# A change to a kernel

A Trainium2 kernel in raw Bass for eight cores. Each change is traced through the code before it is run; then its result is given, and at the end why.

## The inputs

From the reference program:

~~~python
D_MODEL = 1024
BATCH = 8
SEQ = 2048
DEPTH = 1
PLE_DIM = 256
D_FF = 2816
CONV_CH = 512
CONV_K = 3
SSM_WIDTH = 512
SSM_GROUP = 16
SSM_GROUPS = SSM_WIDTH // SSM_GROUP
SSM_STATE = 64
ALPHA = (2.0 * DEPTH) ** 0.25
BETA = (8.0 * DEPTH) ** -0.25
LN_EPS = 1e-5
IN_COLS = 3 * CONV_CH + SSM_WIDTH + 2 * D_MODEL
def setup_inputs(seed: int = 0) -> dict:
    key = jax.random.key(seed)
    ks = jax.random.split(key, 40)
    f32 = jnp.float32
    nrm = lambda k, shape, s: (jax.random.normal(k, shape, f32) * s)
    L = DEPTH
    def gain(k):
        return 1.0 + nrm(k, (L, D_MODEL), 0.01)
    def bias(k, n=D_MODEL):
        return nrm(k, (L, n), 0.01)
    n_idx = jnp.arange(SSM_STATE, dtype=f32)
    lam_re = -0.5 + nrm(ks[20], (L, SSM_GROUPS, SSM_STATE), 0.01)
    lam_im = math.pi * n_idx[None, None, :] + nrm(ks[21], (L, SSM_GROUPS, SSM_STATE), 0.01)
    log_step = jax.random.uniform(ks[22], (L, SSM_GROUPS), f32,
                                  math.log(0.001), math.log(0.1))
    return {
        "x": jax.random.normal(ks[0], (BATCH, SEQ, D_MODEL), f32),
        "p": jax.random.normal(ks[1], (DEPTH, BATCH, SEQ, PLE_DIM), f32),
        "ffn1_w_in": nrm(ks[2], (L, D_MODEL, 2 * D_FF), D_MODEL ** -0.5),
        "ffn1_w_out": nrm(ks[3], (L, D_FF, D_MODEL), BETA * D_FF ** -0.5),
        "ln1_g": gain(ks[4]),
        "ln1_b": bias(ks[5]),
        "mix_w_in": nrm(ks[6], (L, D_MODEL, IN_COLS), D_MODEL ** -0.5),
        "conv_w": nrm(ks[7], (L, CONV_K, CONV_CH), CONV_K ** -0.5),
        "conv_b": bias(ks[8], CONV_CH),
        "conv_w_out": nrm(ks[9], (L, CONV_CH, D_MODEL), BETA * CONV_CH ** -0.5),
        "ssm_lam_re": lam_re,
        "ssm_lam_im": lam_im,
        "ssm_log_step": log_step,
        "ssm_b_re": nrm(ks[23], (L, SSM_GROUPS, SSM_STATE, SSM_GROUP), (2.0 * SSM_GROUP) ** -0.5),
        "ssm_b_im": nrm(ks[24], (L, SSM_GROUPS, SSM_STATE, SSM_GROUP), (2.0 * SSM_GROUP) ** -0.5),
        "ssm_c_re": nrm(ks[25], (L, SSM_GROUPS, SSM_GROUP, SSM_STATE), (2.0 * SSM_STATE) ** -0.5),
        "ssm_c_im": nrm(ks[26], (L, SSM_GROUPS, SSM_GROUP, SSM_STATE), (2.0 * SSM_STATE) ** -0.5),
        "ssm_d": nrm(ks[27], (L, SSM_GROUPS, SSM_GROUP), 1.0),
        "ssm_w_glu": nrm(ks[28], (L, SSM_WIDTH, 2 * D_MODEL), BETA * SSM_WIDTH ** -0.5),
        "mix_w_out": nrm(ks[29], (L, D_MODEL, D_MODEL), BETA * D_MODEL ** -0.5),
        "ln2_g": gain(ks[10]),
        "ln2_b": bias(ks[11]),
        "ffn2_w_in": nrm(ks[12], (L, D_MODEL, 2 * D_FF), D_MODEL ** -0.5),
        "ffn2_w_out": nrm(ks[13], (L, D_FF, D_MODEL), BETA * D_FF ** -0.5),
        "ln3_g": gain(ks[14]),
        "ln3_b": bias(ks[15]),
        "ple_w_in": nrm(ks[16], (L, PLE_DIM, D_MODEL), BETA * PLE_DIM ** -0.5),
        "ple_w_gate": nrm(ks[17], (L, D_MODEL, D_MODEL), D_MODEL ** -0.5),
        "ln4_g": gain(ks[18]),
        "ln4_b": bias(ks[19]),
    }
~~~

## The kernel

This version passes the check below. Parts that the changes do not touch are left out, as marked.

~~~python
import math
from contextlib import ExitStack
import numpy as np
import concourse.bass as bass
import concourse.mybir as mybir
from concourse.bass_utils import run_bass_kernel_spmd
F32 = mybir.dt.float32
BF16 = mybir.dt.bfloat16
U8 = mybir.dt.uint8
AF = mybir.ActivationFunctionType
ALU = mybir.AluOpType
D = 1024
SEQ = 2048
DFF = 2816
NF = DFF // 128
NJ = NF // 2
PLE = 256
ALPHA = 2.0 ** 0.25
EPS = 1e-5
NCORES = 8
HOOK_J = 6
WCH = [(0, 6), (6, 12), (12, 17), (17, 22)]
KB = 1024
def chunk_of(k):
    return [i for i, (a, b) in enumerate(WCH) if a <= k < b][0]
def psum_order():
    out = []
    for m in range(2):
        for st in range(2):
            for j in range(NJ):
                for f in (2 * j, 2 * j + 1):
                    out += [("f", m, st, f, th) for th in range(2)]
                if m == 0 and st == 0 and j == HOOK_J:
                    out += [("pt", bk) for bk in range(8)]
                    out += [("tp", bk) for bk in range(8)]
            for s in range(9):
                if s < 8:
                    out.append(("o", m, st, s))
                if s > 0:
                    out += [("t", m, 1 + 2 * st, s - 1, kb) for kb in range(2)]
            if st == 0:
                out += [("cc", m, ct, th) for ct in range(4) for th in range(2)]
                out += [("su", m, s) for s in range(8)]
                out += [("cb", m, ct, th) for ct in range(4) for th in range(2)]
                out += [("ut", m, q) for q in range(8)]
                out += [("e", m, q) for q in range(8)]
                out += [("y", m, q) for q in range(8)]
                out += [("st", m, q) for q in range(4)]
                for ft in range(8):
                    for th in range(2):
                        out += [("mg", m, ft, th, i) for i in range(3)]
                for s in range(10):
                    if s < 8:
                        out.append(("mo", m, s))
                    if s > 1:
                        out += [("t", m, 2, s - 2, kb) for kb in range(2)]
        out += [("pl", m, s, hf) for s in range(8) for hf in range(2)]
    return out
PSN = {k: i for i, k in enumerate(psum_order())}
def weight_order():
    out = []
    for m in range(2):
        for st in range(2):
            out += [("f", m, st, j) for j in range(NJ)]
            if st == 0:
                out += [("cc", m, 0), ("cc", m, 1), ("su", m), ("cb", m)] + [("mg", m, ft) for ft in range(8)]
        out += [("pg", m, hf) for hf in range(2)]
    return out
WKEYS = weight_order()
WN = {k: i for i, k in enumerate(WKEYS)}
def last_use_of_weights(key):
# ... lines 72 to 78 left out
        return ("cb", key[1], 3, 1)
    if key[0] == "mg":
        return ("mg", key[1], key[2], 1, 2)
    return ("pl", key[1], 7, key[2])
def tile_no(m, ln, s):
    return (m * 4 + ln) * 8 + s
def build_program():
    nc = bass.Bass("TRN2", target_bir_lowering=False)
    es = ExitStack()
    def din(name, shape):
        return nc.dram_tensor(name, list(shape), F32, kind="ExternalInput").ap()
# ... lines 90 to 107 left out
    out_d = nc.dram_tensor("out", [SEQ, D], F32, kind="ExternalOutput").ap()
    OFF = {}
# ... lines 110 to 114 left out
    arena = es.enter_context(nc.sbuf_tensor("arena", [128, cur], U8))
    def view(off, dtype, shape):
        n = 1
        for s in shape:
            n *= s
        a = arena[:, off:off + n * (4 if dtype == F32 else 2)].bitcast(dtype)
        if len(shape) == 1:
            return a
        names = " ".join("d%d" % i for i in range(len(shape)))
        kw = {"d%d" % i: shape[i] for i in range(len(shape) - 1)}
        return a.rearrange("p (%s) -> p %s" % (names, names), **kw)
    mo = OFF["MISC"]
    def misc(shape, dtype=F32):
        nonlocal mo
        n = 1
        for s in shape:
            n *= s
        v = view(mo, dtype, shape)
        mo = (mo + n * (4 if dtype == F32 else 2) + 63) // 64 * 64
        return v
    R1o, R2o = OFF["R1"], OFF["R2"]
    X = view(OFF["X"], F32, [8, 1024])
    XT = view(OFF["XT"], BF16, [8, 1024])
    GB = view(OFF["GB"], F32, [2, 1024])
    H = view(R1o, BF16, [NF, 1024])
    WOUT = view(R2o, BF16, [NF, 1024])
    WS = [view(OFF["R3"] + 8 * KB * i, BF16, [4096]) for i in range(3)]
    WS8 = [w.rearrange("p (k c) -> p k c", k=8) for w in WS]
    TOEP = view(OFF["S5C"], BF16, [32, 128])
    PT = view(OFF["S5C"] + 8 * KB, BF16, [32, 2, 64])
    QT = view(OFF["S5C"] + 16 * KB, BF16, [32, 128])
    IDF = misc([128])
    IDB = misc([128], BF16)
    MASK4 = misc([512])
    CW = misc([4, 4])
    VH = misc([4, 8])
    SC = misc([16, 2])
    A1 = misc([16, 2])
    A2 = misc([16, 2])
    DSK = misc([32])
    LNS = [misc([4]) for _ in range(2)]
    LNA = [misc([4]) for _ in range(2)]
    HALFPI = misc([1])
    SM = misc([22, 16])
    PW16 = misc([2, 16, 16])
    A1C = misc([16, 2])
    A2C = misc([16, 2])
    PWF = misc([2, 16, 8])
    PWR = misc([2, 16, 8])
    TMPA = [misc([512]) for _ in range(2)]
    EPS4 = misc([1])
    EPS1 = misc([1])
    assert mo <= OFF["MISC"] + 16000
    GBs = view(OFF["GB"], F32, [6, 16, 16])
    PN = view(OFF["X"], F32, [16, 2, 128])
    QN = view(OFF["X"] + 16 * KB, F32, [16, 2, 128])
    PPB = view(OFF["X"] + 16 * KB, BF16, [16, 2, 128])
    TA = view(R1o + 32 * KB, F32, [16, 128])
    PPS = view(R1o + 32 * KB, BF16, [32, 128])
    TMASK = view(R1o + 40 * KB, F32, [512])
    TB = view(OFF["S5C"], F32, [16, 128])
    QB = view(OFF["S5C"], BF16, [16, 2, 128])
# ... lines 177 to 179 left out
    EE_ = view(R1o, F32, [16, 2, 128])
    SSTK = view(R1o, BF16, [32, 128])
    MG = view(R1o, BF16, [8, 1024])
    VV = view(R1o + 16 * KB, F32, [4, 8, 129])
    SS = view(R1o + 16 * KB, F32, [16, 2, 129])
    MT = [view(R1o + 16 * KB + 2 * KB * i, F32, [512]) for i in range(6)]
    CBZ = view(R1o + 33 * KB, BF16, [4, 1024])
# ... lines 187 to 189 left out
    UT = view(R2o, BF16, [32, 128])
    ST_ = view(R2o, BF16, [4, 1024])
    SBF = view(R2o + 8 * KB, BF16, [16, 2, 128])
    CB = view(R2o + 8 * KB, F32, [16, 2, 9])
    ZZ = view(R2o, F32, [4, 1024])
    STM = view(R2o + 16 * KB, BF16, [8, 512])
    WMO = view(R2o + 28 * KB, BF16, [8, 1024])
    WPI = view(R1o + 24 * KB, BF16, [2, 1024])
    PTT = view(R1o + 8 * KB, BF16, [2, 1024])
    EEt = [view(R1o + 12 * KB + 2 * KB * i, F32, [512]) for i in range(4)]
    EEp = [view(R1o + 12 * KB + 4 * KB * i, F32, [1024]) for i in range(2)]
    JUNK = view(R1o + 20 * KB, BF16, [1024])
    PSALL = es.enter_context(nc.psum_tensor("psall", [128, 4096], F32))
    def bank(key, h=0):
        b = 2 * (PSN[key] % 4) + h
        return PSALL[:, 512 * b:512 * b + 512]
    def pair(key):
        b = 2 * (PSN[key] % 4)
        return PSALL[:, 512 * b:512 * b + 1024]
    def sem(name):
        return es.enter_context(nc.semaphore(name))
    s_full = sem("psum_full")
# ... lines 212 to 214 left out
    s_gb = sem("gb_loaded")
# ... lines 216 to 229 left out
    s_a = sem("act_steps")
    s_sq = sem("square_done")
    s_var = sem("variance_done")
    s_z4 = sem("ple_sum_done")
    s_xn = sem("normalized")
    s_gm = sem("gain_done")
    s_y = sem("ln_done")
    s_ptan = sem("pro_act")
    s_ptdv = sem("pro_dve")
    s_tm = sem("mixer_tmp")
    s_scan = sem("scan_steps")
    s_sbf = sem("sbf_done")
    s_silu = sem("silu_done")
    s_sig = sem("sigmoid_done")
    s_conv = sem("conv_done")
    s_z0 = sem("conv_first_term")
    def full(eng, key):
        eng.wait_ge(s_full, PSN[key] + 1)
    def free(ins, key):
        ins.then_inc(s_free[PSN[key] % 4], 1)
    def wait_freed(eng, key):
        eng.wait_ge(s_free[PSN[key] % 4], PSN[key] // 4 + 1)
# ... lines 252 to 291 left out
    def pool_program(pool):
# ... lines 293 to 298 left out
        def slot_of(key):
# ... lines 300 to 302 left out
            return n % 3
        def load(key, src):
            i = slot_of(key)
            n = 3584 if key[0] == "mg" else 4096
            pool.dma_start(out=WS[i][:, 0:n], in_=src).then_inc(s_ws[i], 16)
        def load_wout(st, ci):
            a, b = WCH[ci]
            pool.dma_start(out=WOUT[:, a:b, :], in_=wo_d[st][:, a:b, :]).then_inc(s_wo[ci], 16)
        def load_xt(m, th):
            pool.dma_start(out=XT[:, :, th * 512:(th + 1) * 512],
                           in_=xt_d[m, th].rearrange("p (k c) -> p k c", k=8)).then_inc(s_xt[th], 16)
        def ln_pool(m, ln, s):
            n = tile_no(m, ln, s)
            if s == 0:
                pool.wait_ge(s_gb, 32 * (n // 8 + 1))
            pool.wait_ge(s_xn, n + 1)
            pool.tensor_tensor(X[:, s, :], X[:, s, :], GB[:, 0, :], ALU.mult).then_inc(s_gm, 1)
            pool.wait_ge(s_gm, n + 1)
            pool.tensor_tensor(X[:, s, :], X[:, s, :], GB[:, 1, :], ALU.add).then_inc(s_y, 1)
        load_xt(0, 0)
        load(("f", 0, 0, 0), wi_d[0][0])
        load_xt(0, 1)
        for j in (1, 2):
            load(("f", 0, 0, j), wi_d[0][j])
        for m in range(2):
            for st in range(2):
# ... lines 329 to 337 left out
                if st == 0:
                    for q in range(2):
                        load(("cc", m, q), mcc_d[q])
                    load(("su", m), msu_d)
                    for s in range(8):
                        ln_pool(m, 0, s)
                    full(pool, ("o", m, 0, 7))
                    pool.dma_start(out=WMO, in_=mwo_d).then_inc(s_wmo, 16)
                    load(("cb", m), mcb_d)
                    for ft in range(8):
                        load(("mg", m, ft), mmg_d[ft])
                    for j in range(3):
                        load(("f", m, 1, j), wi_d[1][j])
                    for s in range(8):
                        ln_pool(m, 1, s)
            for hf in range(2):
                load(("pg", m, hf), pwg_d[hf])
            if m == 0:
                load(("f", 1, 0, 0), wi_d[0][0])
            for s in range(8):
                ln_pool(m, 2, s)
            full(pool, ("o", m, 1, 7))
            pool.dma_start(out=PTT.rearrange("p k c -> p (k c)"), in_=pt_d[m]).then_inc(s_p, 16)
            pool.dma_start(out=WPI.rearrange("p k c -> p (k c)"), in_=pwi_d).then_inc(s_wpi, 16)
            for s in range(8):
                ln_pool(m, 3, s)
                if m == 0 and s % 4 == 3:
                    full(pool, ("pl", 0, s, 1))
                    load_xt(1, s // 4)
            if m == 0:
                for j in (1, 2):
                    load(("f", 1, 0, j), wi_d[0][j])
    def pe_program(pe):
        order = iter(psum_order())
        def take(key):
            assert next(order) == key, key
            n = PSN[key]
            if n >= 4:
                pe.wait_ge(s_free[n % 4], n // 4)
        def weights(key):
            i = WN[key] % 3
            pe.wait_ge(s_ws[i], 16 * (WN[key] // 3 + 1))
            return i
        def transposes(m, ln, s):
            for kb in range(2):
                take(("t", m, ln, s, kb))
                for kk in range(4):
                    k = 4 * kb + kk
                    ins = pe.transpose(bank(("t", m, ln, s, kb))[:, kk * 128:(kk + 1) * 128],
                                       X[:, s, k * 128:(k + 1) * 128], IDF)
                ins.then_inc(s_full, 1)
        def ffn(m, st):
            for j in range(NJ):
                w = WS8[weights(("f", m, st, j))]
                for fl in range(2):
                    for th in range(2):
                        key = ("f", m, st, 2 * j + fl, th)
                        if j == 0 and fl == 0 and st == 0:
                            pe.wait_ge(s_xt[th], 16 * (m + 1))
                        if j == 0 and fl == 0 and st == 1:
                            wait_freed(pe, ("t", m, 2, 4 * th + 3, 1))
                            wait_freed(pe, ("t", m, 2, 4 * th + 3, 0))
                        take(key)
                        for h in range(2):
                            for k in range(8):
                                ins = pe.matmul(bank(key, h), lhsT=w[:, k, 256 * h + fl * 128:256 * h + fl * 128 + 128],
                                                rhs=XT[:, k, th * 512:(th + 1) * 512], start=k == 0, stop=k == 7)
                        ins.then_inc(s_full, 1)
                if m == 0 and st == 0 and j == HOOK_J:
                    prologue()
            for s in range(9):
                if s < 8:
                    key = ("o", m, st, s)
                    take(key)
                    for h in range(2):
                        for k in range(NF):
                            if s % 4 == 0 and h == 0:
                                wait_freed(pe, ("f", m, st, k, s // 4))
                            if s == 0 and h == 0 and k in (0, 6, 12, 17):
                                pe.wait_ge(s_wo[chunk_of(k)], 16 * (2 * m + st + 1))
                            ins = pe.matmul(bank(key, h), lhsT=H[:, k, s * 128:(s + 1) * 128],
                                            rhs=WOUT[:, k, h * 512:(h + 1) * 512], start=k == 0, stop=k == NF - 1)
                    ins.then_inc(s_full, 1)
                if s > 0:
                    pe.wait_ge(s_y, tile_no(m, 2 * st, s - 1) + 1)
                    transposes(m, 1 + 2 * st, s - 1)
        def prologue():
            pe.wait_ge(s_ptdv, 1)
            for bk in range(8):
                take(("pt", bk))
                for i in range(4):
                    gp, ri = 2 * bk + i // 2, i % 2
                    ins = pe.transpose(bank(("pt", bk))[:, i * 128:(i + 1) * 128], PN[:, gp, ri, :], IDF)
                ins.then_inc(s_full, 1)
            pe.wait_ge(s_qt, 64)
            pe.wait_ge(s_pps, 64)
            for bk in range(8):
                take(("tp", bk))
                for gl in range(4):
                    g = 4 * bk + gl
                    ins = pe.matmul(bank(("tp", bk))[:, gl * 128:(gl + 1) * 128], lhsT=PPS[:, g, :], rhs=QT[:, g, :],
                                    start=True, stop=True)
                ins.then_inc(s_full, 1)
        def mixer(m):
            for ct in range(4):
                if ct % 2 == 0:
                    w = WS8[weights(("cc", m, ct // 2))]
                for th in range(2):
                    key = ("cc", m, ct, th)
                    if ct == 0:
                        wait_freed(pe, ("t", m, 1, 4 * th + 3, 0))
                        wait_freed(pe, ("t", m, 1, 4 * th + 3, 1))
                    take(key)
                    for h in range(2):
                        c0 = 256 * h + (ct % 2) * 128
                        for k in range(8):
                            ins = pe.matmul(bank(key, h), lhsT=w[:, k, c0:c0 + 128],
                                            rhs=XT[:, k, th * 512:(th + 1) * 512], start=k == 0, stop=k == 7)
                    ins.then_inc(s_full, 1)
            w = WS8[weights(("su", m))]
            for s in range(8):
# ... lines 459 to 538 left out
            for s in range(10):
                if s < 8:
# ... lines 541 to 544 left out
                    for h in range(2):
                        for k in range(8):
                            ins = pe.matmul(bank(key, h), lhsT=MG[:, k, s * 128:(s + 1) * 128],
                                            rhs=WMO[:, k, h * 512:(h + 1) * 512], start=k == 0, stop=k == 7)
                    ins.then_inc(s_full, 1)
                if s > 1:
                    pe.wait_ge(s_y, tile_no(m, 1, s - 2) + 1)
                    transposes(m, 2, s - 2)
        def ple(m):
            sl = [weights(("pg", m, 0)), weights(("pg", m, 1))]
            pe.wait_ge(s_p, 16 * (m + 1))
            pe.wait_ge(s_wpi, 16 * (m + 1))
            for s in range(8):
                for kb in range(2):
                    wait_freed(pe, ("t", m, 3, s, kb))
                for hf in range(2):
                    key = ("pl", m, s, hf)
                    take(key)
                    for kt in range(2):
                        pe.matmul(bank(key, 0), lhsT=PTT[:, kt, s * 128:(s + 1) * 128],
                                  rhs=WPI[:, kt, hf * 512:(hf + 1) * 512], start=kt == 0, stop=kt == 1)
                    for k in range(8):
                        ins = pe.matmul(bank(key, 1), lhsT=XT[:, k, s * 128:(s + 1) * 128],
                                        rhs=WS8[sl[hf]][:, k, :], start=k == 0, stop=k == 7)
                    ins.then_inc(s_full, 1)
        pe.wait_ge(s_idf, 2)
        pe.wait_ge(s_const, 2)
        for m in range(2):
            ffn(m, 0)
            mixer(m)
            ffn(m, 1)
            ple(m)
    def act_program(act):
        na = 0
        def evac_t(m, ln, s):
            key = ("t", m, ln, s, 0)
            full(act, key)
            free(act.activation(out=XT[:, 0:4, s * 128:(s + 1) * 128],
                                in_=bank(key).rearrange("p (a b) -> p a b", a=4), func=AF.Copy), key)
        def ln(m, l, s, src_key, epsap, junk):
            nonlocal na
            n = tile_no(m, l, s)
            sl = s % 2
            if src_key is None:
                act.wait_ge(s_z4, 8 * m + s + 1)
            else:
                wait_freed(act, src_key)
            act.activation(out=junk, in_=X[:, s, :], func=AF.Square, accum_out=LNA[sl][:, 0:1]).then_inc(s_sq, 1)
            act.wait_ge(s_var, n + 1)
            act.activation(out=LNA[sl][:, 1:2], in_=LNS[sl][:, 3:4], func=AF.Ln, bias=epsap).then_inc(s_a, 1)
            na += 1
            act.wait_ge(s_a, na)
            act.activation(out=LNA[sl][:, 2:3], in_=LNA[sl][:, 1:2], func=AF.Exp, scale=-0.5).then_inc(s_a, 1)
            na += 1
            act.wait_ge(s_a, na)
            act.activation(out=LNA[sl][:, 3:4], in_=LNS[sl][:, 1:2], func=AF.Identity,
                           scale=LNA[sl][:, 2:3]).then_inc(s_a, 1)
            na += 1
            act.wait_ge(s_a, na)
            act.activation(out=X[:, s, :], in_=X[:, s, :], func=AF.Identity, bias=LNA[sl][:, 3:4],
                           scale=LNA[sl][:, 2:3]).then_inc(s_xn, 1)
        def prologue_pe_part():
            for bk in range(8):
                key = ("pt", bk)
                full(act, key)
                for gpl in range(2):
                    gp = 2 * bk + gpl
                    ins = act.activation(out=PT[:, 2 * gp:2 * gp + 2, :, :],
                                         in_=bank(key)[:, gpl * 256:(gpl + 1) * 256].rearrange(
                                             "p (ri par n) -> p par ri n", ri=2, par=2), func=AF.Copy)
                free(ins, key)
            act.wait_ge(s_ptdv, 2)
            act.activation(out=PPB[:, :, 0, :], in_=TA, func=AF.Copy).then_inc(s_ptan, 1)
            act.activation(out=PPB[:, :, 1, :], in_=PN[:, :, 1, :], func=AF.Copy).then_inc(s_ptan, 1)
        def ffn(m, st):
            for f in range(NF):
                for th in range(2):
                    u = 2 * f + th
                    if m == 0 and st == 0 and f == 2 * HOOK_J + 2 and th == 0:
                        prologue_pe_part()
                    if m == 0 and st == 0 and u == 1:
                        act.wait_ge(s_par, 16)
                        act.activation(out=DT, in_=LS, func=AF.Exp).then_inc(s_ptan, 1)
                    if m == 0 and st == 0 and u == 2:
                        act.wait_ge(s_v, 2)
                        act.activation(out=MAG, in_=AA, func=AF.Exp, scale=1.0 / 32)
                        act.activation(out=ZI, in_=TH, func=AF.Sin, scale=1.0 / 32)
                        act.activation(out=ZR, in_=TH, func=AF.Sin, scale=1.0 / 32,
                                       bias=HALFPI).then_inc(s_ptan, 2)
                    key = ("f", m, st, f, th)
                    full(act, key)
                    if u >= 2:
                        wait_freed(act, ("f", m, st, (u - 2) // 2, th))
                    act.activation(out=TMPA[u % 2], in_=bank(key, 0), func=AF.Silu).then_inc(s_silu, 1)
                    if m == 0 and st == 0 and u == 4 * HOOK_J + 3:
                        act.wait_ge(s_ptdv, 1)
                        act.activation(out=QB, in_=QN, func=AF.Copy).then_inc(s_ptan, 1)
            for s in range(8):
                if s == 0:
                    wait_freed(act, ("f", m, st, NF - 1, 1))
                    wait_freed(act, ("f", m, st, NF - 1, 0))
                ln(m, 2 * st, s, ("o", m, st, s), EPS4, TMPA[0].bitcast(BF16))
                if s > 0:
                    evac_t(m, 1 + 2 * st, s - 1)
            evac_t(m, 1 + 2 * st, 7)
        def mixer(m):
            for ct in range(4):
                for th in range(2):
# ... lines 653 to 655 left out
                    if u >= 2:
                        wait_freed(act, ("cc", m, (u - 2) // 2, th))
                    act.activation(out=TMPA[u % 2], in_=bank(key, 1), func=AF.Copy).then_inc(s_silu, 1)
            for s in range(0, 8, 2):
                key = ("su", m, s)
# ... lines 661 to 695 left out
            for ft in range(8):
                for th in range(2):
# ... lines 698 to 702 left out
                    full(act, k0)
                    act.activation(out=t1, in_=bank(k0, 0), func=AF.Sigmoid).then_inc(s_sig, 1)
                    free(act.activation(out=t2, in_=bank(k0, 1), func=AF.Sigmoid), k0)
                    full(act, k1)
                    act.activation(out=t3, in_=bank(k1, 0), func=AF.Sigmoid).then_inc(s_sig, 1)
            for s in range(8):
                ln(m, 1, s, ("mo", m, s), EPS1, TMPA[0].bitcast(BF16))
                if s > 1:
                    evac_t(m, 2, s - 2)
            evac_t(m, 2, 6)
            evac_t(m, 2, 7)
        def ple(m):
            for s in range(8):
                for hf in range(2):
                    u = 2 * s + hf
                    key = ("pl", m, s, hf)
                    full(act, key)
                    if u >= 2:
                        wait_freed(act, ("pl", m, (u - 2) // 2, hf))
                    act.activation(out=TMPA[u % 2], in_=bank(key, 1), func=AF.Sigmoid).then_inc(s_sig, 1)
                ln(m, 3, s, None, EPS1, JUNK)
        act.wait_ge(s_const, 2)
        for m in range(2):
            ffn(m, 0)
# ... lines 727 to 729 left out
    def dve_program(dve):
        nv = 0
        def chain(ins):
            nonlocal nv
            ins.then_inc(s_v, 1)
            nv += 1
            dve.wait_ge(s_v, nv)
        def tt(o, a, b, op):
            chain(dve.tensor_tensor(o, a, b, op))
        def ts(o, a, s1, s2, op0, op1=None):
            if s2 is None:
                chain(dve.tensor_scalar(o, a, s1, None, op0))
            else:
                chain(dve.tensor_scalar(o, a, s1, s2, op0, op1))
        def cp(o, a):
            chain(dve.tensor_copy(o, a))
        def evac_t(m, ln, s):
            key = ("t", m, ln, s, 1)
            full(dve, key)
            free(dve.tensor_copy(XT[:, 4:8, s * 128:(s + 1) * 128], bank(key).rearrange("p (a b) -> p a b", a=4)), key)
        def ln(m, l, s, src, src_key, scal):
            n = tile_no(m, l, s)
            sl = s % 2
            if n >= 2:
                dve.wait_ge(s_xn, n - 1)
            if l == 0:
                dve.wait_ge(s_x[s], 16 * (m + 1))
            if src_key is not None:
                full(dve, src_key)
            ins = dve.scalar_tensor_tensor(out=X[:, s, :], in0=X[:, s, :], scalar=scal, in1=src, op0=ALU.mult,
                                           op1=ALU.add, accum_out=LNS[sl][:, 0:1])
            if src_key is None:
                ins.then_inc(s_z4, 1)
                dve.wait_ge(s_z4, 8 * m + s + 1)
            else:
                free(ins, src_key)
                wait_freed(dve, src_key)
            ts(LNS[sl][:, 1:2], LNS[sl][:, 0:1], -1.0 / 1024, None, ALU.mult)
            tt(LNS[sl][:, 2:3], LNS[sl][:, 1:2], LNS[sl][:, 1:2], ALU.mult)
            dve.wait_ge(s_sq, n + 1)
            dve.scalar_tensor_tensor(out=LNS[sl][:, 3:4], in0=LNA[sl][:, 0:1], scalar=1.0 / 1024, in1=LNS[sl][:, 2:3],
                                     op0=ALU.mult, op1=ALU.subtract).then_inc(s_var, 1)
        def prologue():
            dve.wait_ge(s_ptan, 1)
            tt(AA, LR, DT, ALU.mult)
            tt(TH, LI, DT, ALU.mult)
# ... lines 776 to 854 left out
            def v4(ap):
                return ap.rearrange("p g (s j) -> p g s j", s=8)
            def pw_b(pw, ri):
                return pw[:, ri, :, :].unsqueeze(3).broadcast_to([128, 16, 8, 16])
            def bc_b(x):
                return x.unsqueeze(2).broadcast_to([128, 16, 8, 16])
# ... lines 861 to 879 left out
        def prologue_pe_part():
            dve.wait_ge(s_qt, 64)
            irb = IR.unsqueeze(2).broadcast_to([128, 16, 128])
            iib = II.unsqueeze(2).broadcast_to([128, 16, 128])
            Pr, Pi = PN[:, :, 0, :], PN[:, :, 1, :]
            full(dve, ("pt", 7))
            tt(TA, Pr, irb, ALU.mult)
            tt(TB, Pi, iib, ALU.mult)
            tt(TA, TA, TB, ALU.subtract)
            tt(TB, Pi, irb, ALU.mult)
            tt(Pr, Pr, iib, ALU.mult)
            dve.tensor_tensor(Pi, TB, Pr, ALU.add).then_inc(s_ptdv, 1)
            dve.wait_ge(s_ptdv, 2)
            for bk in range(8):
                key = ("tp", bk)
                full(dve, key)
                if bk > 0:
                    wait_freed(dve, ("tp", bk - 1))
                tt(TMASK, bank(key), MASK4, ALU.mult)
                for gl in range(4):
                    g = 4 * bk + gl
                    ins = dve.scalar_tensor_tensor(out=TOEP[:, g, :], in0=IDF, scalar=DSK[:, g:g + 1],
                                                   in1=TMASK[:, gl * 128:(gl + 1) * 128], op0=ALU.mult, op1=ALU.add)
                free(ins, key)
        def ffn(m, st):
            steps = prologue() if m == 0 and st == 0 else iter(())
            for f in range(NF):
                for th in range(2):
                    u = 2 * f + th
                    key = ("f", m, st, f, th)
                    full(dve, key)
                    dve.wait_ge(s_silu, (2 * m + st) * 44 + 8 * (m + st) + u + 1)
                    free(dve.tensor_tensor(H[:, f, th * 512:(th + 1) * 512], TMPA[u % 2], bank(key, 1), ALU.mult), key)
                    next(steps, None)
                    if m == 0 and st == 0 and u == 4 * HOOK_J + 3:
                        for _ in steps:
                            pass
                        prologue_pe_part()
            for s in range(8):
                ln(m, 2 * st, s, pair(("o", m, st, s)), ("o", m, st, s), 2 * ALPHA)
                if s > 0:
                    evac_t(m, 1 + 2 * st, s - 1)
            evac_t(m, 1 + 2 * st, 7)
        def mixer(m):
            for ct in range(4):
                for th in range(2):
# ... lines 926 to 962 left out
            def bv(ap4, off):
                return ap4[:, :, :, off:off + 113:16]
# ... lines 965 to 1008 left out
            for ft in range(8):
                for th in range(2):
                    u = 2 * ft + th
                    hs = slice(th * 512, (th + 1) * 512)
                    k0, k1, k2 = [("mg", m, ft, th, i) for i in range(3)]
                    t1, t2, t3 = MT[3 * (u % 2):3 * (u % 2) + 3]
                    dve.wait_ge(s_sig, 48 * m + 2 * u + 2)
                    full(dve, k2)
                    free(dve.tensor_tensor(t1, bank(k2), t1, ALU.mult), k2)
                    free(dve.tensor_tensor(t3, bank(k1, 1), t3, ALU.mult), k1)
                    wait_freed(dve, k1)
                    tt(t2, t3, t2, ALU.mult)
                    wait_freed(dve, k2)
                    dve.tensor_tensor(MG[:, ft, hs], t1, t2, ALU.add).then_inc(s_tm, 1)
            for s in range(8):
                ln(m, 1, s, pair(("mo", m, s)), ("mo", m, s), ALPHA)
                if s > 1:
                    evac_t(m, 2, s - 2)
            evac_t(m, 2, 6)
            evac_t(m, 2, 7)
        def ple(m):
            for s in range(8):
                for hf in range(2):
                    u = 2 * s + hf
                    key = ("pl", m, s, hf)
                    full(dve, key)
                    dve.wait_ge(s_sig, 48 * m + 32 + u + 1)
                    free(dve.tensor_tensor(EEt[2 * (s % 2) + hf], bank(key, 0), TMPA[u % 2], ALU.mult), key)
                for hf in range(2):
                    wait_freed(dve, ("pl", m, s, hf))
                ln(m, 3, s, EEp[s % 2], None, ALPHA)
        dve.memset(IDF, 1.0)
        dve.memset(MASK4, 1.0)
        dve.memset(HALFPI, math.pi / 2)
        dve.memset(EPS4, 4 * EPS)
        dve.memset(EPS1, EPS)
        dve.memset(VH, 0.0)
        dve.memset(SC, 0.0).then_inc(s_const, 1)
        dve.wait_ge(s_idf, 2)
        dve.tensor_copy(IDB, IDF).then_inc(s_const, 1)
        for m in range(2):
            ffn(m, 0)
# ... lines 1051 to 1060 left out
_NC_CACHE = {}
def kernel(**inputs):
# ... lines 1063 to 1067 left out
    def rows(a):
        return a.reshape(-1, 128, a.shape[1]).transpose(1, 0, 2)
    def flat(a, lead):
        return np.ascontiguousarray(a).reshape(a.shape[:lead] + (-1,))
    def by_state(a):
        return a.reshape((16, 2, 64) + a.shape[2:]).transpose((1, 2, 0) + tuple(range(3, a.ndim + 1))).reshape(
            (128, 16) + a.shape[2:])
# ... lines 1075 to 1096 left out
    shared["ssm_d"] = np.ascontiguousarray(np.tile(f["ssm_d"].T, (8, 1)))
# ... lines 1098 to 1111 left out
~~~

## The check

Each version is built for the chip and then run in the instruction-level simulator with its race detector on. The run must end, and the outputs must be finite and agree with the reference within bounds. A version can fail by a data race, a semaphore race, a deadlock, NaN or inf, wrong values, a read of memory that it has not written, or a refusal by the build. The simulator fills memory that was never written with NaN and refuses most reads of bytes that still belong to an earlier tile.

## Change 1, to the kernel above

~~~diff
--- before.py
+++ after.py
@@ -37,7 +37,7 @@
                 if s < 8:
                     out.append(("o", m, st, s))
                 if s > 0:
-                    out += [("t", m, 1 + 2 * st, s - 1, kb) for kb in range(2)]
+                    out.append(("t", m, 1 + 2 * st, s - 1))
             if st == 0:
                 out += [("cc", m, ct, th) for ct in range(4) for th in range(2)]
                 out += [("su", m, s) for s in range(8)]
@@ -53,8 +53,8 @@
                     if s < 8:
                         out.append(("mo", m, s))
                     if s > 1:
-                        out += [("t", m, 2, s - 2, kb) for kb in range(2)]
-        out += [("pl", m, s, hf) for s in range(8) for hf in range(2)]
+                        out.append(("t", m, 2, s - 2))
+        out += [(k, m, s) for s in range(8) for k in ("pg", "pe")]
     return out
 PSN = {k: i for i, k in enumerate(psum_order())}
 def weight_order():
@@ -79,7 +79,7 @@
         return ("cb", key[1], 3, 1)
     if key[0] == "mg":
         return ("mg", key[1], key[2], 1, 2)
-    return ("pl", key[1], 7, key[2])
+    return ("pg", key[1], 7)
 def tile_no(m, ln, s):
     return (m * 4 + ln) * 8 + s
 def build_program():
@@ -145,25 +145,28 @@
     QT = view(OFF["S5C"] + 16 * KB, BF16, [32, 128])
     IDF = misc([128])
     IDB = misc([128], BF16)
+    XBo = mo
     MASK4 = misc([512])
+    PWF = misc([2, 16, 8])
+    PWR = misc([2, 16, 8])
+    XB = [view(XBo + 2 * KB * i, BF16, [1024]) for i in range(2)]
     CW = misc([4, 4])
     VH = misc([4, 8])
     SC = misc([16, 2])
     A1 = misc([16, 2])
     A2 = misc([16, 2])
     DSK = misc([32])
-    LNS = [misc([4]) for _ in range(2)]
-    LNA = [misc([4]) for _ in range(2)]
+    LNS = [misc([6]) for _ in range(2)]
     HALFPI = misc([1])
     SM = misc([22, 16])
     PW16 = misc([2, 16, 16])
     A1C = misc([16, 2])
     A2C = misc([16, 2])
-    PWF = misc([2, 16, 8])
-    PWR = misc([2, 16, 8])
+    TO = mo
     TMPA = [misc([512]) for _ in range(2)]
     EPS4 = misc([1])
     EPS1 = misc([1])
+    MHALF = misc([1])
     assert mo <= OFF["MISC"] + 16000
     GBs = view(OFF["GB"], F32, [6, 16, 16])
     PN = view(OFF["X"], F32, [16, 2, 128])
@@ -196,9 +199,8 @@
     WMO = view(R2o + 28 * KB, BF16, [8, 1024])
     WPI = view(R1o + 24 * KB, BF16, [2, 1024])
     PTT = view(R1o + 8 * KB, BF16, [2, 1024])
-    EEt = [view(R1o + 12 * KB + 2 * KB * i, F32, [512]) for i in range(4)]
     EEp = [view(R1o + 12 * KB + 4 * KB * i, F32, [1024]) for i in range(2)]
-    JUNK = view(R1o + 20 * KB, BF16, [1024])
+    T_LN = [view(TO, F32, [1024])] * 3 + [view(R1o + 20 * KB, F32, [1024])]
     PSALL = es.enter_context(nc.psum_tensor("psall", [128, 4096], F32))
     def bank(key, h=0):
         b = 2 * (PSN[key] % 4) + h
@@ -231,9 +233,9 @@
     s_sq = sem("square_done")
     s_var = sem("variance_done")
     s_z4 = sem("ple_sum_done")
-    s_xn = sem("normalized")
-    s_gm = sem("gain_done")
+    s_rstd = sem("rstd_done")
     s_y = sem("ln_done")
+    s_xb = sem("xb_cast")
     s_ptan = sem("pro_act")
     s_ptdv = sem("pro_dve")
     s_tm = sem("mixer_tmp")
@@ -311,14 +313,11 @@
         def load_xt(m, th):
             pool.dma_start(out=XT[:, :, th * 512:(th + 1) * 512],
                            in_=xt_d[m, th].rearrange("p (k c) -> p k c", k=8)).then_inc(s_xt[th], 16)
-        def ln_pool(m, ln, s):
+        def rstd(m, ln, s):
             n = tile_no(m, ln, s)
-            if s == 0:
-                pool.wait_ge(s_gb, 32 * (n // 8 + 1))
-            pool.wait_ge(s_xn, n + 1)
-            pool.tensor_tensor(X[:, s, :], X[:, s, :], GB[:, 0, :], ALU.mult).then_inc(s_gm, 1)
-            pool.wait_ge(s_gm, n + 1)
-            pool.tensor_tensor(X[:, s, :], X[:, s, :], GB[:, 1, :], ALU.add).then_inc(s_y, 1)
+            st = LNS[n % 2]
+            pool.wait_ge(s_var, n + 1)
+            pool.tensor_tensor(st[:, 5:6], st[:, 3:4], MHALF, ALU.pow).then_inc(s_rstd, 1)
         load_xt(0, 0)
         load(("f", 0, 0, 0), wi_d[0][0])
         load_xt(0, 1)
@@ -340,7 +339,7 @@
                         load(("cc", m, q), mcc_d[q])
                     load(("su", m), msu_d)
                     for s in range(8):
-                        ln_pool(m, 0, s)
+                        rstd(m, 0, s)
                     full(pool, ("o", m, 0, 7))
                     pool.dma_start(out=WMO, in_=mwo_d).then_inc(s_wmo, 16)
                     load(("cb", m), mcb_d)
@@ -349,20 +348,20 @@
                     for j in range(3):
                         load(("f", m, 1, j), wi_d[1][j])
                     for s in range(8):
-                        ln_pool(m, 1, s)
+                        rstd(m, 1, s)
             for hf in range(2):
                 load(("pg", m, hf), pwg_d[hf])
             if m == 0:
                 load(("f", 1, 0, 0), wi_d[0][0])
             for s in range(8):
-                ln_pool(m, 2, s)
+                rstd(m, 2, s)
             full(pool, ("o", m, 1, 7))
             pool.dma_start(out=PTT.rearrange("p k c -> p (k c)"), in_=pt_d[m]).then_inc(s_p, 16)
             pool.dma_start(out=WPI.rearrange("p k c -> p (k c)"), in_=pwi_d).then_inc(s_wpi, 16)
             for s in range(8):
-                ln_pool(m, 3, s)
+                rstd(m, 3, s)
                 if m == 0 and s % 4 == 3:
-                    full(pool, ("pl", 0, s, 1))
+                    full(pool, ("pg", 0, s))
                     load_xt(1, s // 4)
             if m == 0:
                 for j in (1, 2):
@@ -379,13 +378,14 @@
             pe.wait_ge(s_ws[i], 16 * (WN[key] // 3 + 1))
             return i
         def transposes(m, ln, s):
-            for kb in range(2):
-                take(("t", m, ln, s, kb))
-                for kk in range(4):
-                    k = 4 * kb + kk
-                    ins = pe.transpose(bank(("t", m, ln, s, kb))[:, kk * 128:(kk + 1) * 128],
-                                       X[:, s, k * 128:(k + 1) * 128], IDF)
-                ins.then_inc(s_full, 1)
+            key = ("t", m, ln, s)
+            n = tile_no(m, ln - 1, s)
+            pe.wait_ge(s_xb, 24 * m + 8 * (ln - 1) + s + 1)
+            take(key)
+            psb = bank(key).bitcast(BF16)
+            for k in range(8):
+                ins = pe.transpose(psb[:, k * 128:(k + 1) * 128], XB[n % 2][:, k * 128:(k + 1) * 128], IDB)
+            ins.then_inc(s_full, 1)
         def ffn(m, st):
             for j in range(NJ):
                 w = WS8[weights(("f", m, st, j))]
@@ -395,8 +395,8 @@
                         if j == 0 and fl == 0 and st == 0:
                             pe.wait_ge(s_xt[th], 16 * (m + 1))
                         if j == 0 and fl == 0 and st == 1:
-                            wait_freed(pe, ("t", m, 2, 4 * th + 3, 1))
-                            wait_freed(pe, ("t", m, 2, 4 * th + 3, 0))
+                            for i in range(4):
+                                wait_freed(pe, ("t", m, 2, 4 * th + i))
                         take(key)
                         for h in range(2):
                             for k in range(8):
@@ -419,7 +419,6 @@
                                             rhs=WOUT[:, k, h * 512:(h + 1) * 512], start=k == 0, stop=k == NF - 1)
                     ins.then_inc(s_full, 1)
                 if s > 0:
-                    pe.wait_ge(s_y, tile_no(m, 2 * st, s - 1) + 1)
                     transposes(m, 1 + 2 * st, s - 1)
         def prologue():
             pe.wait_ge(s_ptdv, 1)
@@ -445,8 +444,8 @@
                 for th in range(2):
                     key = ("cc", m, ct, th)
                     if ct == 0:
-                        wait_freed(pe, ("t", m, 1, 4 * th + 3, 0))
-                        wait_freed(pe, ("t", m, 1, 4 * th + 3, 1))
+                        for i in range(4):
+                            wait_freed(pe, ("t", m, 1, 4 * th + i))
                     take(key)
                     for h in range(2):
                         c0 = 256 * h + (ct % 2) * 128
@@ -548,25 +547,27 @@
                                             rhs=WMO[:, k, h * 512:(h + 1) * 512], start=k == 0, stop=k == 7)
                     ins.then_inc(s_full, 1)
                 if s > 1:
-                    pe.wait_ge(s_y, tile_no(m, 1, s - 2) + 1)
                     transposes(m, 2, s - 2)
         def ple(m):
             sl = [weights(("pg", m, 0)), weights(("pg", m, 1))]
             pe.wait_ge(s_p, 16 * (m + 1))
             pe.wait_ge(s_wpi, 16 * (m + 1))
             for s in range(8):
-                for kb in range(2):
-                    wait_freed(pe, ("t", m, 3, s, kb))
+                wait_freed(pe, ("t", m, 3, s))
+                key = ("pg", m, s)
+                take(key)
                 for hf in range(2):
-                    key = ("pl", m, s, hf)
-                    take(key)
+                    for k in range(8):
+                        ins = pe.matmul(bank(key, hf), lhsT=XT[:, k, s * 128:(s + 1) * 128],
+                                        rhs=WS8[sl[hf]][:, k, :], start=k == 0, stop=k == 7)
+                ins.then_inc(s_full, 1)
+                key = ("pe", m, s)
+                take(key)
+                for hf in range(2):
                     for kt in range(2):
-                        pe.matmul(bank(key, 0), lhsT=PTT[:, kt, s * 128:(s + 1) * 128],
-                                  rhs=WPI[:, kt, hf * 512:(hf + 1) * 512], start=kt == 0, stop=kt == 1)
-                    for k in range(8):
-                        ins = pe.matmul(bank(key, 1), lhsT=XT[:, k, s * 128:(s + 1) * 128],
-                                        rhs=WS8[sl[hf]][:, k, :], start=k == 0, stop=k == 7)
-                    ins.then_inc(s_full, 1)
+                        ins = pe.matmul(bank(key, hf), lhsT=PTT[:, kt, s * 128:(s + 1) * 128],
+                                        rhs=WPI[:, kt, hf * 512:(hf + 1) * 512], start=kt == 0, stop=kt == 1)
+                ins.then_inc(s_full, 1)
         pe.wait_ge(s_idf, 2)
         pe.wait_ge(s_const, 2)
         for m in range(2):
@@ -575,34 +576,24 @@
             ffn(m, 1)
             ple(m)
     def act_program(act):
-        na = 0
         def evac_t(m, ln, s):
-            key = ("t", m, ln, s, 0)
+            key = ("t", m, ln, s)
             full(act, key)
-            free(act.activation(out=XT[:, 0:4, s * 128:(s + 1) * 128],
-                                in_=bank(key).rearrange("p (a b) -> p a b", a=4), func=AF.Copy), key)
-        def ln(m, l, s, src_key, epsap, junk):
-            nonlocal na
+            free(act.activation(out=XT[:, :, s * 128:(s + 1) * 128],
+                                in_=bank(key).bitcast(BF16).rearrange("p (a b) -> p a b", a=8), func=AF.Copy), key)
+        def square(m, l, s, src_key):
             n = tile_no(m, l, s)
-            sl = s % 2
             if src_key is None:
                 act.wait_ge(s_z4, 8 * m + s + 1)
             else:
                 wait_freed(act, src_key)
-            act.activation(out=junk, in_=X[:, s, :], func=AF.Square, accum_out=LNA[sl][:, 0:1]).then_inc(s_sq, 1)
-            act.wait_ge(s_var, n + 1)
-            act.activation(out=LNA[sl][:, 1:2], in_=LNS[sl][:, 3:4], func=AF.Ln, bias=epsap).then_inc(s_a, 1)
-            na += 1
-            act.wait_ge(s_a, na)
-            act.activation(out=LNA[sl][:, 2:3], in_=LNA[sl][:, 1:2], func=AF.Exp, scale=-0.5).then_inc(s_a, 1)
-            na += 1
-            act.wait_ge(s_a, na)
-            act.activation(out=LNA[sl][:, 3:4], in_=LNS[sl][:, 1:2], func=AF.Identity,
-                           scale=LNA[sl][:, 2:3]).then_inc(s_a, 1)
-            na += 1
-            act.wait_ge(s_a, na)
-            act.activation(out=X[:, s, :], in_=X[:, s, :], func=AF.Identity, bias=LNA[sl][:, 3:4],
-                           scale=LNA[sl][:, 2:3]).then_inc(s_xn, 1)
+            if s >= 2 and l < 3:
+                full(act, ("t", m, l + 1, s - 2))
+            act.activation(out=XB[n % 2], in_=X[:, s, :], func=AF.Square, accum_out=LNS[n % 2][:, 4:5]).then_inc(s_sq, 1)
+        def cast(m, l, s):
+            n = tile_no(m, l, s)
+            act.wait_ge(s_y, n + 1)
+            act.activation(out=XB[n % 2], in_=X[:, s, :], func=AF.Copy).then_inc(s_xb, 1)
         def prologue_pe_part():
             for bk in range(8):
                 key = ("pt", bk)
@@ -640,12 +631,10 @@
                         act.wait_ge(s_ptdv, 1)
                         act.activation(out=QB, in_=QN, func=AF.Copy).then_inc(s_ptan, 1)
             for s in range(8):
-                if s == 0:
-                    wait_freed(act, ("f", m, st, NF - 1, 1))
-                    wait_freed(act, ("f", m, st, NF - 1, 0))
-                ln(m, 2 * st, s, ("o", m, st, s), EPS4, TMPA[0].bitcast(BF16))
+                square(m, 2 * st, s, ("o", m, st, s))
                 if s > 0:
                     evac_t(m, 1 + 2 * st, s - 1)
+                cast(m, 2 * st, s)
             evac_t(m, 1 + 2 * st, 7)
         def mixer(m):
             for ct in range(4):
@@ -706,21 +695,20 @@
                     full(act, k1)
                     act.activation(out=t3, in_=bank(k1, 0), func=AF.Sigmoid).then_inc(s_sig, 1)
             for s in range(8):
-                ln(m, 1, s, ("mo", m, s), EPS1, TMPA[0].bitcast(BF16))
+                square(m, 1, s, ("mo", m, s))
                 if s > 1:
                     evac_t(m, 2, s - 2)
+                cast(m, 1, s)
             evac_t(m, 2, 6)
             evac_t(m, 2, 7)
         def ple(m):
             for s in range(8):
-                for hf in range(2):
-                    u = 2 * s + hf
-                    key = ("pl", m, s, hf)
-                    full(act, key)
-                    if u >= 2:
-                        wait_freed(act, ("pl", m, (u - 2) // 2, hf))
-                    act.activation(out=TMPA[u % 2], in_=bank(key, 1), func=AF.Sigmoid).then_inc(s_sig, 1)
-                ln(m, 3, s, None, EPS1, JUNK)
+                key = ("pg", m, s)
+                full(act, key)
+                if s >= 2:
+                    act.wait_ge(s_z4, 8 * m + s - 1)
+                free(act.activation(out=EEp[s % 2], in_=pair(key), func=AF.Sigmoid), key)
+                square(m, 3, s, None)
         act.wait_ge(s_const, 2)
         for m in range(2):
             ffn(m, 0)
@@ -743,32 +731,34 @@
                 chain(dve.tensor_scalar(o, a, s1, s2, op0, op1))
         def cp(o, a):
             chain(dve.tensor_copy(o, a))
-        def evac_t(m, ln, s):
-            key = ("t", m, ln, s, 1)
-            full(dve, key)
-            free(dve.tensor_copy(XT[:, 4:8, s * 128:(s + 1) * 128], bank(key).rearrange("p (a b) -> p a b", a=4)), key)
-        def ln(m, l, s, src, src_key, scal):
+        def ln(m, l, s, src, src_key, scal, eps):
             n = tile_no(m, l, s)
-            sl = s % 2
-            if n >= 2:
-                dve.wait_ge(s_xn, n - 1)
+            st = LNS[n % 2]
             if l == 0:
                 dve.wait_ge(s_x[s], 16 * (m + 1))
             if src_key is not None:
                 full(dve, src_key)
             ins = dve.scalar_tensor_tensor(out=X[:, s, :], in0=X[:, s, :], scalar=scal, in1=src, op0=ALU.mult,
-                                           op1=ALU.add, accum_out=LNS[sl][:, 0:1])
+                                           op1=ALU.add, accum_out=st[:, 0:1])
             if src_key is None:
                 ins.then_inc(s_z4, 1)
                 dve.wait_ge(s_z4, 8 * m + s + 1)
             else:
                 free(ins, src_key)
                 wait_freed(dve, src_key)
-            ts(LNS[sl][:, 1:2], LNS[sl][:, 0:1], -1.0 / 1024, None, ALU.mult)
-            tt(LNS[sl][:, 2:3], LNS[sl][:, 1:2], LNS[sl][:, 1:2], ALU.mult)
+            ts(st[:, 1:2], st[:, 0:1], -1.0 / 1024, None, ALU.mult)
+            chain(dve.scalar_tensor_tensor(out=st[:, 2:3], in0=st[:, 1:2], scalar=st[:, 1:2], in1=eps, op0=ALU.mult,
+                                           op1=ALU.subtract))
+            if s == 0:
+                dve.wait_ge(s_gb, 32 * (n // 8 + 1))
+            chain(dve.scalar_tensor_tensor(out=T_LN[l], in0=X[:, s, :], scalar=st[:, 1:2], in1=GB[:, 0, :], op0=ALU.add,
+                                           op1=ALU.mult))
             dve.wait_ge(s_sq, n + 1)
-            dve.scalar_tensor_tensor(out=LNS[sl][:, 3:4], in0=LNA[sl][:, 0:1], scalar=1.0 / 1024, in1=LNS[sl][:, 2:3],
+            dve.scalar_tensor_tensor(out=st[:, 3:4], in0=st[:, 4:5], scalar=1.0 / 1024, in1=st[:, 2:3],
                                      op0=ALU.mult, op1=ALU.subtract).then_inc(s_var, 1)
+            dve.wait_ge(s_rstd, n + 1)
+            dve.scalar_tensor_tensor(out=X[:, s, :], in0=T_LN[l], scalar=st[:, 5:6], in1=GB[:, 1, :], op0=ALU.mult,
+                                     op1=ALU.add).then_inc(s_y, 1)
         def prologue():
             dve.wait_ge(s_ptan, 1)
             tt(AA, LR, DT, ALU.mult)
@@ -916,10 +906,7 @@
                             pass
                         prologue_pe_part()
             for s in range(8):
-                ln(m, 2 * st, s, pair(("o", m, st, s)), ("o", m, st, s), 2 * ALPHA)
-                if s > 0:
-                    evac_t(m, 1 + 2 * st, s - 1)
-            evac_t(m, 1 + 2 * st, 7)
+                ln(m, 2 * st, s, pair(("o", m, st, s)), ("o", m, st, s), 2 * ALPHA, EPS4)
         def mixer(m):
             for ct in range(4):
                 for th in range(2):
@@ -1021,27 +1008,21 @@
                     wait_freed(dve, k2)
                     dve.tensor_tensor(MG[:, ft, hs], t1, t2, ALU.add).then_inc(s_tm, 1)
             for s in range(8):
-                ln(m, 1, s, pair(("mo", m, s)), ("mo", m, s), ALPHA)
-                if s > 1:
-                    evac_t(m, 2, s - 2)
-            evac_t(m, 2, 6)
-            evac_t(m, 2, 7)
+                ln(m, 1, s, pair(("mo", m, s)), ("mo", m, s), ALPHA, EPS1)
         def ple(m):
             for s in range(8):
-                for hf in range(2):
-                    u = 2 * s + hf
-                    key = ("pl", m, s, hf)
-                    full(dve, key)
-                    dve.wait_ge(s_sig, 48 * m + 32 + u + 1)
-                    free(dve.tensor_tensor(EEt[2 * (s % 2) + hf], bank(key, 0), TMPA[u % 2], ALU.mult), key)
-                for hf in range(2):
-                    wait_freed(dve, ("pl", m, s, hf))
-                ln(m, 3, s, EEp[s % 2], None, ALPHA)
+                key = ("pe", m, s)
+                full(dve, key)
+                wait_freed(dve, ("pg", m, s))
+                free(dve.tensor_tensor(EEp[s % 2], pair(key), EEp[s % 2], ALU.mult), key)
+                wait_freed(dve, key)
+                ln(m, 3, s, EEp[s % 2], None, ALPHA, EPS1)
         dve.memset(IDF, 1.0)
         dve.memset(MASK4, 1.0)
         dve.memset(HALFPI, math.pi / 2)
         dve.memset(EPS4, 4 * EPS)
         dve.memset(EPS1, EPS)
+        dve.memset(MHALF, -0.5)
         dve.memset(VH, 0.0)
         dve.memset(SC, 0.0).then_inc(s_const, 1)
         dve.wait_ge(s_idf, 2)
~~~

### Trace

1. The hunks in order.
 - `psum_order`: one `("t", …)` key per tile instead of two; `pl` pairs become `("pg", m, s)` and `("pe", m, s)`.
 - `last_use_of_weights`: the gate weights end at `("pg", m, 7)`.
 - `misc`: PWF/PWR move next to MASK4; XB overlays those bytes; LNS grows to 6, LNA goes; T_LN overlays TMPA (or R1+20 KB for l=3); MHALF added.
 - Semaphores: `s_xn`, `s_gm` go; `s_rstd`, `s_xb` come.
 - Pool: `ln_pool` becomes `rstd`, one pow; XT reload waits on `pg`.
 - PE: bf16 transposes out of XB into one bank; `ple` does gate, then embedding.
 - ACT: `evac_t` takes all eight blocks; `square` and `cast` replace `ln`; `ple` does one sigmoid over a pair.
 - DVE: `ln` does the affine work; its `evac_t` goes; `ple` is reworked; MHALF memset.

2. PSUM slots. `take` waits for `s_free[n % 4]` to reach `n // 4`, so each key needs exactly one `free`. The `t` key is now freed once, by ACT's `evac_t`. `pg` is freed by ACT's sigmoid, `pe` by DVE's multiply. One each, so the slot counts hold. A transpose writes 8×128 bf16 = 2048 bytes, one bank. The Trainium skill's PSUM page says a transpose writes its input dtype; contiguous even runs on 4-byte starts land in place, as these do.

3. XB bytes. MASK4 takes 512×4 = 2048 bytes, PWF and PWR 2×16×8×4 = 1024 each, so XB[0] covers MASK4 and XB[1] covers PWF and PWR. Is MASK4 still read when `square` for tile 0 writes XB[0]? That square waits for `("o",0,0,0)` to be freed by DVE. DVE's MASK4 reads are chained `tt` calls in `prologue_pe_part`, at u = 27, long before. PWF and PWR belong to the prologue, whose steps are exhausted at the same point (some of those lines are left out). XB[1] is closed as far as the printed lines show.

4. XB reuse. Square at s=2 writes XB[0] after `full(act, ("t", m, l + 1, 0))`, so PE has read tile 0's cast. At s=0 and s=1 the earlier users were tiles 6 and 7 of the previous norm, whose `evac_t` on ACT already waited for `full`. For l=3 no transposes follow. The cast count: l = 0, 1, 2 give 24 per m, and PE waits for `24 * m + 8 * (ln - 1) + s + 1`: ln=1 s=0 gives 1, ln=2 s=0 gives 9, ln=3 s=7 gives 24, m=1 ln=1 s=0 gives 25. These agree.

5. ACT order in the first norm: square 1 waits for o 1 freed; `evac_t` 0 waits for transpose 0, which PE issues after o 1 and which needs cast 0, already issued. Cast 1 waits for `s_y` 2, from DVE, which needs `s_rstd` 2 from Pool, which needs `s_var` 2, which needs `s_sq` 2 from square 1. No cycle. In the mixer norm the same runs with a lag of two.

6. Norm arithmetic: st[1] = −mean, st[2] = mean² − eps, st[3] = sumsq/1024 − st[2] = var + eps, st[5] = pow(st[3], −0.5). T_LN = (x − mean)·g, and X = T_LN·rstd + b. MHALF is set before `s_const`, long before the first `s_var`. The operands of Pool's pow are all in SBUF. LNS[n % 2] is rewritten at n+2 only after DVE waited for `s_rstd` of n, so Pool's read is past.

7. T_LN over TMPA: DVE writes it after `full` of an o or mo key. Every TMPA read in ffn is DVE's own, and PE's `wait_freed` on the f keys precedes the o keys. ACT's next TMPA write is after cast 7, which waited for `s_y` of the last tile, the last T_LN read. Closed.

8. `ple` buffers: the sigmoid into EEp[s % 2] for s ≥ 2 waits `s_z4` ≥ 8m + s − 1, which is the sum of tile s−2 that read that buffer. DVE waits for `pg` freed before reading it in `pe`. Closed.

9. Which waits went with the removed increments? The old `ple` on ACT had `func=AF.Sigmoid).then_inc(s_sig, 1)`, 16 times per m. The new line is `free(act.activation(out=EEp[s % 2], in_=pair(key), func=AF.Sigmoid), key)`, with no `s_sig`. Who still waits on `s_sig`? DVE's old `48 * m + 32 + u + 1` in `ple` is removed. The mixer's `dve.wait_ge(s_sig, 48 * m + 2 * u + 2)` stands above the context of the hunk at 1021 and in no other hunk, so it is unchanged.

10. Counts by hand. The mixer's ACT loop increments twice per u, 16 values of u: 32 per m. The removed wait `48 * m + 32 + u + 1` confirms that a mixer contributes 32 and a `ple` 16.
 - m=0, u=0: wait for 2; reached from k0 and k1 of u=0. u=15: wait for 32; reached.
 - m=0 `ple` now adds 0, so `s_sig` stays at 32.
 - m=1, u=0: wait for 50. That needs 18 more increments.

11. Can ACT run 18 increments ahead? DVE stands at u=0 and has freed neither k1 nor k2 of ft=0, th=0. In PSUM order the keys are k0,k1,k2 of u=0, then k0,k1,k2 of u=1. ACT frees k0 itself. PE can fill k0 of u=1 in the fourth slot and k1 of u=1 in the slot of the first k0. The next key, k2 of u=1, reuses the slot of k1 of u=0, whose `free` is DVE's `free(dve.tensor_tensor(t3, …), k1)` behind the stuck wait. So ACT can give at most two increments for u=0 and two for u=1: `s_sig` stops at 36, short of 50. Even all of m=1's mixer gives only 64, and u=15 would ask for 80.

12. Could an unseen line supply the 16? Parts of `mixer` are left out, but they are unchanged, and the passing version's counts leave no spare increments at m=0. The hang follows from printed lines.

13. Remaining places: `load_xt(1, 0)` waits for `pg` at s=3, after XT columns 0 to 511 are read; fine. sp_program, which waits before reloading GB and storing X, is left out and not judged.

14. Weighing: norms, XB reuse and PSUM slots in the first half trace clean. The forecast is that the second half's mixer stops at its first merge step: DVE waits for `s_sig` 50, ACT and PE wait for slots that DVE holds. It happens on every schedule, so a deadlock is expected as the first failure.

Verdict before the run: it deadlocks (chance of passing: 3 in 100).

### Result

The version deadlocked.

~~~text
DeadlockException: Deadlock detected!
simulate(): machine quiescent with 5 timeline(s) still parked — deadlock:
  Core 0: ACT waits for DVE, DVE waits for ACT.
  Core 0: ACT is stuck at I-9392 (EventSemaphore, just before kernel.py:693): mixer_tmp (Sem151) is 16 and must be >= 17. DVE I-12157 (TensorTensor, kernel.py:1009) would add 1, but comes 8 instructions after I-12149, where DVE is stuck; 15 more instructions would add to it.
  Core 0: DVE is stuck at I-12149 (EventSemaphore, just before kernel.py:1004): sigmoid_done (Sem155) is 36 and must be >= 50. ACT I-9394 (Activation, kernel.py:693) would add 1, but comes 2 instructions after I-9392, where ACT is stuck; 27 more instructions would add to it.
  Core 0: SP is stuck at I-125 (EventSemaphore, just before kernel.py:278): ln_done (Sem147) is 40 and must be >= 48. DVE I-12306 (TensorScalarPtr, kernel.py:760) would add 1, but comes 157 instructions after I-12149, where DVE is stuck; 23 more instructions would add to it.
  Core 0: PE is stuck at I-6327 (EventSemaphore, just before kernel.py:535): psum_free1 (Sem102) is 95 and must be >= 96. ACT I-9401 (Activation, kernel.py:694) would add 1, but comes 9 instructions after I-9392, where ACT is stuck; 34 more instructions would add to it.
  Core 0: PL is stuck at I-370 (EventSemaphore, just before kernel.py:309): psum_full (Sem100) is 385 and must be >= 386. PE I-6331 (Matmult, kernel.py:535) would add 1, but comes 4 instructions after I-6327, where PE is stuck; 134 more instructions would add to it.
~~~

## Trying a fix

Steps 9 to 12 found it: DVE needs sigmoid_done 50 at kernel.py:1004 and has 36, since `ple` no longer adds 16 per half. ACT's mixer_tmp wait (16, needs 17) follows from that. The repair is to drop the multiplier from 48 to 32; no other printed wait counts `s_sig`.

~~~diff
--- before.py
+++ after.py
@@ -1000,5 +1000,5 @@
                     k0, k1, k2 = [("mg", m, ft, th, i) for i in range(3)]
                     t1, t2, t3 = MT[3 * (u % 2):3 * (u % 2) + 3]
-                    dve.wait_ge(s_sig, 48 * m + 2 * u + 2)
+                    dve.wait_ge(s_sig, 32 * m + 2 * u + 2)
                     full(dve, k2)
                     free(dve.tensor_tensor(t1, bank(k2), t1, ALU.mult), k2)
~~~

With m=1 the wait asks for 34 at u=0 and 64 at u=15, exactly what ACT's two sigmoids per step give; m=0 is unchanged. The new risk is what the hang hid: the rest of the second half, the last store and the first comparison with the reference. The traced buffers, slots and casts count correctly across both halves, and the GB and X reloads in left-out lines wait on `s_y`, whose total is unchanged. A pass is likely. Chance of passing: 88 in 100.

The patched version passed the check.

The run confirms the count: the patched version passed the check in the simulator and was not run on a chip. The patch cures the fault and keeps all of change 1. It gives up no overlap, since each step again waits for its own two counted sigmoids. Putting the missing increments back in `ple` would also mend it. "GB and X reloads in left-out lines wait on `s_y`" guesses at those lines.

## Why change 1 failed

The deciding rule comes from the code: an absolute wait must match the increments that exist.

Before the change, the first half's `ple` supplied the part of the `48 * m` term that the mixer did not, so the second half's merge steps found the count they asked for.

A chip would hang as well (not run): the Trainium skill's page on hangs names unsatisfiable semaphore waits as a cause.

The trace in hindsight. The forecast was right, by the real cause: steps 9 to 11 decided it, and their numbers recount.

Step 14, "ACT and PE wait for slots that DVE holds", is false for ACT: the message has it on `mixer_tmp`, a wait in left-out lines; PE's slot is right.

Step 4, "tiles 6 and 7 of the previous norm, whose `evac_t`", is false before l=0 at m=1: norm l=3 has no `evac_t`; the earlier writer is ACT's own square.

Step 7, "PE's `wait_freed` on the f keys precedes the o keys", is false at s=0: there only th=0 is waited for, th=1 at s=4.

The patched version passes with the same XB, T_LN and SP order, closing steps 3 and 13 in the simulator.

To carry over. When a change adds or drops a `then_inc` on a semaphore that counts across repeated passes, recompute the total per pass and every absolute wait on that semaphore, including those in functions the diff does not touch, for a later pass as well as the first.
